# A change to a kernel

A Trainium2 kernel in raw Bass. Each change is traced through the code before it is run; then its result is given, and at the end why.

## The inputs

From the reference program:

~~~python
D_MODEL = 1024
BATCH = 1
SEQ = 512
DEPTH = 2
CTX_LEN = 256
GRID_W = 64
N_MIXERS = 4
GROUP_W = D_MODEL // N_MIXERS
D_MIX = GROUP_W * N_MIXERS
HEAD_DIM = 64
HG_DK = 64
HG_DV = 64
HG_HEADS = GROUP_W // HG_DV
HG_CHUNK = 64
GA_HEADS = GROUP_W // HEAD_DIM
GA_KV = GA_HEADS // 2
DF_V = 64
DF_QK = DF_V // 2
DF_HEADS = GROUP_W // DF_V
WN_HEADS = GROUP_W // HEAD_DIM
WN_KV = WN_HEADS // 2
WINDOW = 128
Q_BLOCK = 128
ROPE_THETA = 10000.0
LN_EPS = 1e-5
RMS_EPS = 1e-6
IN_WIDTHS = (
    HG_HEADS * HG_DK, HG_HEADS * HG_DV, HG_HEADS * HG_DK, HG_HEADS * HG_DK,
    GA_HEADS * HEAD_DIM, GA_KV * HEAD_DIM, GA_KV * HEAD_DIM,
    DF_HEADS * 2 * DF_QK, DF_HEADS * 2 * DF_QK, DF_HEADS * DF_V,
    WN_HEADS * HEAD_DIM, WN_KV * HEAD_DIM, WN_KV * HEAD_DIM,
    D_MIX,
)
IN_WIDTH = sum(IN_WIDTHS)
SPLIT_AT = tuple(int(v) for v in np.cumsum(IN_WIDTHS)[:-1])
DEPTH_2 = 1
MIX_W = D_MODEL // N_MIXERS
N_Q_HEADS = MIX_W // HEAD_DIM
N_KV_HEADS = 2
GMLP_GROUPS = 4
def setup_inputs(seed=0):
    out = dict(first_inputs(seed))
    for name, value in second_inputs(seed + 1).items():
        if name != "x":
            out[name + "_2"] = value
    return out
def setup_inputs(seed=0):
    import zlib
    import numpy as np
    out = dict(_drawn_inputs(seed))
    spreads = {}
    factors = {'ctx': 2.81,
     'b_ada': 4.551,
     'hg_lb_logits': 8.0,
     'hg_norm_g': 23.847,
     'ga_q_norm_g': 27.336,
     'ga_k_norm_g': 26.377,
     'df_lambda': 5.825,
     'df_subln_g': 35.593,
     'wn_sink': 64.0}
    for name, (base, spread) in spreads.items():
        noise = np.random.default_rng([zlib.crc32(name.encode()), seed]).standard_normal(out[name].shape)
        drawn = base * np.exp(spread * noise) if base else spread * noise
        out[name] = __import__('jax').numpy.asarray(drawn.astype(out[name].dtype))
    for name, factor in factors.items():
        out[name] = (out[name] * factor).astype(out[name].dtype)
    return out
~~~

## The kernel

This version passes the check below. Parts that the changes do not touch are left out, as marked.

~~~python
import math
from contextlib import ExitStack
import numpy as np
import concourse.bass as bass
from concourse import mybir
from concourse.alu_op_type import AluOpType as ALU
F32 = mybir.dt.float32
U8 = mybir.dt.uint8
I32 = mybir.dt.int32
F32R = mybir.dt.float32r
ACT = mybir.ActivationFunctionType
AX = mybir.AxisListType.X
P = 128
D = 1024
KT = D // P
SEQ, CTX = 512, 256
TOK = SEQ + CTX
LT, CT = SEQ // P, CTX // P
TT = LT + CT
DEPTH = 2
GRID_W = 64
# ... lines 22 to 58 left out
    def at(self, *name):
        assert name in self.value or not self.counted, name
        return self.sem, self.value.get(name, 1)
# ... lines 62 to 73 left out
    def at(self, *name):
        assert name in self.value or not self.counted, name
        return self.sem, self.value.get(name, 1)
# ... lines 77 to 97 left out
def alongside(main, n_main, filler, n_filler):
    done = 0
    for i, _ in enumerate(main):
        while done * n_main < (i + 1) * n_filler:
            if next(filler, None) is None:
# ... lines 103 to 106 left out
def run(stream):
    for _ in stream:
        pass
# ... lines 110 to 117 left out
def list_weights(ring, a):
# ... lines 119 to 129 left out
    for l in range(DEPTH):
# ... lines 131 to 141 left out
        rows(("g0", l), w, C_G, 512)
        rows(("g1", l), w, C_G + 512, 512)
# ... lines 144 to 158 left out
        for half in range(2):
# ... lines 160 to 173 left out
def build(nc, a, out):
    ctx = ExitStack()
    with ctx:
# ... lines 177 to 202 left out
        at = 0
# ... lines 204 to 208 left out
        R_HT, R_WORK, R_V, R_G, R_QK, R_RING, R_TMP = regions
# ... lines 210 to 230 left out
        def bank(b):
            return psum[:, b, :]
# ... lines 233 to 267 left out
        yt_hi = part(R_HT.start, KT * TOK).rearrange("p (k t) -> p k t", k=KT)
        yt_lo = parts(R_G.start, TT, D)
# ... lines 270 to 341 left out
        mm_done, turn_done = steps("products_by_pe"), steps("transposes_by_pe")
# ... lines 343 to 356 left out
        gate_act = steps("gate_rows_by_act")
        y_act, y_dve = steps("y_turned_by_act"), steps("y_turned_by_dve")
# ... lines 359 to 405 left out
        WIDTH = {"ai": 256, "b": 512, "c": 512, "cv": 256, "d": 512, "g0": 512, "g1": 512, "out0": 512, "out1": 512,
# ... lines 407 to 469 left out
        def head_before(l, k, i):
# ... lines 471 to 473 left out
            steps_ = attention_steps(l)
            k = [j for j in range(len(steps_)) if head_number(l, j) <= n][-1]
            kind, m, e = steps_[k]
# ... lines 477 to 494 left out
        def turn_banks(l):
            steps_, place = attention_steps(l), {}
            uses = [("q", 0)]
            for i in range(len(steps_) + 4):
                if i + 2 < len(steps_) and steps_[i + 2][2] == 0:
                    uses.append(("q", tile_number(l, i + 2)))
                if 0 <= i - 2 < len(steps_):
                    uses = uses + [("t", i - 2) + x for x in turns_of(l, i - 2)]
                if 0 <= i - 4 < len(steps_) and steps_[i - 4][2] == last_e(steps_[i - 4][0]):
# ... lines 504 to 552 left out
        def tensor_program(pe):
            free = {}
            def bank_free(b, steps_value):
                free[b] = steps_value
# ... lines 557 to 563 left out
            def keep_going(b, n):
                for _ in range(n):
                    pe.matmul(bank(b)[:, 0:P], ident[:], ident[:], start=True, stop=True)
# ... lines 567 to 570 left out
            def ada(parts_):
                for l, n in parts_:
# ... lines 573 to 581 left out
                    bank_free(0, [ada_act.at("row", l, n)])
# ... lines 583 to 585 left out
                    pe.wait_ge(*ada_act.at("row", l, n))
                    transposes(raw[n % 2], 4, b).then_inc(turn_done(("ada", l, n)), 1)
                    bank_free(b, [ada_dve.at("column", l, n)])
                    yield True
            def modulate(l, m, x_tile):
                if l == 0:
                    pe.wait_ge(*x_loads[m].at(m))
                for half in range(2):
# ... lines 594 to 596 left out
                    bank_free(b, [(h_dve if half and l == 0 else h_act).at("h", l, m)])
# ... lines 598 to 618 left out
            def scan_inputs(l, t):
                for name, s, t0, t1 in hg_tiles(l):
# ... lines 621 to 629 left out
                    bank_free(b, [scan_dve.at("q", l, t, s) if name == "q" else scan_act.at(name, l, t, s)])
            def scan(l, t):
                banks = scan_banks(l)
                def level_mm(level, keys, queries, evacuated):
                    for g in range(0, scan_groups(l), 2):
# ... lines 635 to 644 left out
                        for hh in range(2):
                            bank_free(banks["level", level, g + hh], [evacuated(g + hh)])
                def turn_rows_of(src, tiles, use, at_src=0):
# ... lines 648 to 652 left out
                    bank_free(b, [scan_act.at("rows", l, t, *use)])
                def make_states(use, sums):
# ... lines 655 to 657 left out
                    for i, terms in enumerate(sums):
                        for n, (row, s) in enumerate(terms):
                            mm = pe.matmul(bank(b)[:, i * P:(i + 1) * P], key_rows[:, row, :], v_a[:, s, t * P:(t + 1) * P], start=n == 0, stop=n == len(terms) - 1)
                    mm.then_inc(scan_mm(("state", l, t) + use), 1)
                    bank_free(b, [scan_act.at("state", l, t, *use)])
# ... lines 663 to 679 left out
                pe.wait_ge(*rows_act.at("row", "ai", l, TT - 1))
# ... lines 681 to 692 left out
                for j in range(last_q_of(l)):
# ... lines 694 to 700 left out
                    bank_free(b, [scan_act.at("o", l, t, j)])
                yield True
            def turn_keys(l, tag, m):
# ... lines 704 to 709 left out
                bank_free(b, [keys_act.at("k", tag, l, m)])
            def stream(l, t):
                tiles = stream_tiles(t)
                for p, (tag, m) in enumerate(tiles):
# ... lines 714 to 721 left out
                    bank_free(b, [rows_act.at("row", tag, l, m)])
# ... lines 723 to 729 left out
            def gate(l, n):
                tag = "g%d" % n
                for m in range(last_q_of(l)):
                    open_bank(0)
                    yield from product_pieces(tag, l, m, 0, h_t, m == last_q_of(l) - 1, m == 0)
                    bank_free(0, [gate_act.at("row", tag, l, m)])
# ... lines 736 to 739 left out
            def prepare(l, k, banks):
# ... lines 741 to 750 left out
                bank_free(b, [qt_act.at("q", l, n)])
            def scores(l, k):
# ... lines 753 to 774 left out
                for j in range(2):
                    bank_free(map_bank(l, k, j), [soft_act.at("p", l, k, j)])
            def turn_weights(l, k, which, banks):
                kind, m, e = attention_steps(l)[k]
                blocks = blocks_of(kind, m)
                for i, half in which:
# ... lines 781 to 787 left out
                    bank_free(b, [turn_read(l, k, i, half)])
            def sum_values(l, k):
# ... lines 790 to 798 left out
                    for half in range((len(blocks) + 2) // 3):
                        pe.wait_ge(*turn_read(l, k_, i, half))
                for x, (_, w, s) in enumerate(blocks):
                    for j, (k_, i, h) in enumerate(heads):
                        mm = pe.matmul(bank(b)[64 * j:64 * j + 64, u * P:(u + 1) * P], value(kind, s, h), head_turned(l, k_, i)[0:w, x * P:(x + 1) * P],
                                       start=x == 0, stop=x == len(blocks) - 1)
                mm.then_inc(att_mm(("v", l, k)), 1)
                if e == last_e(kind):
                    bank_free(b, [ot_act.at("o", l, tile_number(l, k))])
            def turn_heads(l, k, banks):
                n = tile_number(l, k)
                b = banks["o", n]
                open_bank(b)
                pe.wait_ge(*ot_act.at("o", l, n))
                transposes((heads_t_2 if l == 2 else heads_t)[:, n % 2, :], 2, b).then_inc(turn_done(("o", l, n)), 1)
                bank_free(b, [o_dve.at("o", l, n)])
            def attend(l):
                steps_, banks = attention_steps(l), turn_banks(l)
                prepare(l, 0, banks)
                for i in range(len(steps_) + 4):
                    if i + 2 < len(steps_) and steps_[i + 2][2] == 0:
                        prepare(l, i + 2, banks)
                    if l == 2 and i == 0:
                        open_bank(map_bank(l, 0, 0))
                        keep_going(map_bank(l, 0, 0), 4)
                    if i < len(steps_):
                        scores(l, i)
                    turns = turns_of(l, i - 2) if 0 <= i - 2 < len(steps_) else []
                    if turns:
                        turn_weights(l, i - 2, turns[0:2], banks)
                    if 0 <= i - 3 < len(steps_):
                        sum_values(l, i - 3)
                    if turns:
                        turn_weights(l, i - 2, turns[2:], banks)
                    if 0 <= i - 4 < len(steps_) and steps_[i - 4][2] == last_e(steps_[i - 4][0]):
                        turn_heads(l, i - 4, banks)
                    yield True
            def turn_y(l, m):
                for half in range(2):
# ... lines 838 to 845 stand in the diff
            def spread_gate(l, v):
                for half in range(2):
                    open_bank(2 + half)
                    pe.wait_ge(*bc_dve.at("diag", l, v, half))
                    pe.matmul(bank(2 + half), ones, diag[:, 4 * half:4 * half + 4, :].rearrange("p i n -> p (i n)"),
                              start=True, stop=True).then_inc(turn_done(("gate", l, v, half)), 1)
                    bank_free(2 + half, [bc_act.at("gate", l, v, half)])
            def out_tile(l, n, m, ks):
                last, tag, b = m == last_q_of(l) - 1, "out%d" % n, m % 4
                for k in ks:
                    hi, lo = out_parts(l, 4 * n + k // 2)
                    if m == 0 and k % 2 == 0:
                        pe.wait_ge(*lo_dve.at(out_key(l, 4 * n + k // 2)))
                    if n == 0 and k % 4 == 0:
                        pe.wait_ge(*y_dve.at("y", l, m, k // 4))
                    y_hi_, y_lo_ = yt_hi[:, k, m * P:(m + 1) * P], yt_lo[m][:, k * P:(k + 1) * P]
                    pe.matmul(bank(b), y_lo_, hi[:, k % 2, :], start=k == 0, stop=False)
                    pe.matmul(bank(b), y_hi_, lo[:, k % 2, :], start=False, stop=False)
                    mm = pe.matmul(bank(b), y_hi_, hi[:, k % 2, :], start=False, stop=k == KT - 1)
                    if last and k % 2:
                        mm.then_inc(mm_done(("weights", ring.number(tag, l, k // 2))), 1)
                    if not last and k == KT - 1:
# ... lines 868 to 879 stand in the diff
                    out_tile(l, 0, m, range(amid, KT))
                    bank_free(m % 4, [tail_dve.at("read", l, 0, m)])
                    if m < (2 if l < DEPTH - 1 else 1):
                        spread_gate(l, m)
                for m in range(last_q):
                    open_bank(m % 4)
                    out_tile(l, 1, m, range(KT))
                    bank_free(m % 4, [tail_dve.at("read", l, 1, m)])
                    if m >= 1 and l < DEPTH - 1:
                        pe.wait_ge(*tail_dve.at("z", l, m - 1))
                        modulate(l + 1, m - 1, z[:, m - 1, :])
            def layer(l):
                for t in range(2):
                    beside = stream(l, t)
                    for m in range(AHEAD):
                        if t == 0 and l == 0 and m + 2 < TT:
                            modulate(0, m + 2, stage_x[m + 2])
                        next(beside)
                        if t == 0 and l > 0 and m == 0:
                            pe.wait_ge(*tail_dve.at("z", l - 1, TT - 1))
                            modulate(l, TT - 1, z[:, TT - 1, :])
                    scan_inputs(l, t)
                    next(beside)
# ... lines 903 to 908 stand in the diff
                for m in range(LT):
                    for half in range(2):
                        b = turned_bank(which, m, half)
                        open_bank(b)
                        if half == 0:
                            keep_going(b, ((0, 14, 28, 4), (0, 13, 13, 4))[which][m])
                        pe.wait_ge(*rms_act.at("row", which, m))
                        transposes(raw[half], 4, b).then_inc(turn_done(("xn", which, m, half)), 1)
                        bank_free(b, [(rms_act, rms_dve)[half].at("xn", which, m)])
            def feature_mm(i, b):
                open_bank(b)
                pe.wait_ge(*lo_dve.at(("fm", i)))
                hi, lo = parts_2(("fm", i))
                if i == 2:
                    keep_going(b, 6)
                for k in range(KT):
                    if i == 2:
                        pe.wait_ge(*xlo_dve.at("x", k))
                    mm = product_3(bank(b)[:, 0:SEQ], hi[:, k, :], lo[:, k, :], x_hi[k], x_lo[k], k == 0, k == KT - 1)
                mm.then_inc(mm_done(("weights", ring.number("fm", i))), 1)
            def product_rows_2(tag, m):
                b, rows = m % 2, slice(m * P, (m + 1) * P)
                per = SLOT // WIDTH[tag]
                for k in range(KT):
                    key = (tag, 2, k // per)
                    if tag == "ng":
                        if m == 0 and k == 0:
                            pe.wait_ge(*ring.landed(*key))
                        w = ring.view(*key)[:, k, :]
                        pe.matmul(bank(b)[:, 0:P], x_lo[k][:, rows].bitcast(F32), w, start=k == 0, stop=False)
                        mm = pe.matmul(bank(b)[:, 0:P], x_hi[k][:, rows].bitcast(F32), w, start=False, stop=k == KT - 1)
                    else:
                        if m == 0 and k % per == 0:
                            pe.wait_ge(*lo_dve.at(key))
                        hi, lo = parts_2(key)
                        w_hi, w_lo = hi[:, k % per, :], lo[:, k % per, :]
                        dst = bank(b)[:, 0:WIDTH[tag]]
                        pe.matmul(dst, x_lo[k][:, rows], w_hi, start=k == 0, stop=False)
                        pe.matmul(dst, x_hi[k][:, rows], w_lo, start=False, stop=False)
# ... lines 948 to 952 left out
            def turn_rows(src, name, m):
                open_bank(4 + m % 2)
                transposes(src[:, m, :], 2, 4 + m % 2).then_inc(turn_done(("y2", name, m)), 1)
                bank_free(4 + m % 2, [yt_act.at("y2", name, m)])
            def later_2(due):
                p, what, m = due
                if what == "mix":
# ... lines 960 to 965 left out
                    bank_free(b, [row2_dve.at("mixed", m)])
# ... lines 967 to 969 left out
                elif what == "keys":
# ... lines 971 to 974 left out
                    bank_free(b, [keys_act.at("k2", m)])
                elif what == "conformer":
# ... lines 977 to 982 left out
                    bank_free(b, [row2_act.at("conformer", m)])
                elif what == "turn row":
                    pe.wait_ge(*row2_act.at("conformer silu", m))
                    turn_rows(y_row, "row", m)
            def compressed_2(p):
                if p == 3:
                    for i in range(2):
                        feature_mm(i, 6 + i)
                        bank_free(6 + i, [(fm_act, fm_dve)[i].at("read", i)])
                if p in (8, 12):
# ... lines 993 to 1002 left out
                    bank_free(b, [cmp_act.at("hidden", i)])
                if p in (9, 13):
# ... lines 1005 to 1010 left out
                    bank_free(b, [cmp_act.at("compressed", i)])
                if p == 11:
                    open_bank(2)
                    keep_going(2, 9)
                    pe.wait_ge(*cmp_dve.at("kc"))
                    pe.transpose(bank(2)[:, 0:N_CMP], kc_rows[0:N_CMP, :], ident[0:N_CMP, 0:N_CMP]).then_inc(turn_done(("kc",)), 1)
                    bank_free(2, [cmp_act.at("kc")])
            def rows_2():
                due = sorted(LATER_2)
                for p, (tag, m) in enumerate(ROWS2):
                    open_bank(m % 2)
                    product_rows_2(tag, m)
                    bank_free(m % 2, [row2_act.at("read", tag, m)])
# ... lines 1024 to 1029 left out
            def block_2_inputs():
# ... lines 1031 to 1033 left out
                bank_free(0, [rms_act.at("cols_b")])
                open_bank(1)
                pe.transpose(bank(1)[:, 0:32], rows_pe[0:32, :], ident[0:32, 0:32]).then_inc(turn_done(("cols_pe",)), 1)
                bank_free(1, [rms_act.at("cols_pe")])
# ... lines 1038 to 1040 left out
                bank_free(2, [rms_act.at("ws")])
                rms_turned(0)
                for n, i in enumerate(range(2, 12)):
                    feature_mm(i, n % 4)
                    bank_free(n % 4, [(fm_dve if i in (7, 9) else fm_act).at("read", i)])
                run(rows_2())
            def attend_2():
                run(attend(2))
# ... lines 1049 to 1055 left out
            def product_wide(keys, lhs_of, lhs_ready, done_by, name, together=1):
                def blocks_of_tile(m, numbers):
                    for n in numbers:
                        hi, lo = split_pair(keys[n])
                        l_hi, l_lo = lhs_of(n)
                        for half in range(2):
# ... lines 1062 to 1066 left out
                            if n == len(keys) - 1:
                                names = [(name, m, half)] + ([("read", keys[i]) for i in numbers] if (m, half) == (LT - 1, 1) else [])
                                mm.then_inc(mm_done(*names), 1)
                                bank_free(b, [done_by(m, half)])
                    return mm
                open_bank(0)
                keep_going(0, 8)
# ... lines 1074 to 1085 left out
            def mixing():
                for d in range(KT):
                    for n in range(4):
# ... lines 1089 to 1091 left out
                        if d == 0 and n == 0:
                            keep_going(b, 11)
# ... lines 1094 to 1097 left out
                        bank_free(b, [mix_act.at("sig", d, n)])
                    hi, lo = split_pair(("branch", d))
                    pe.wait_ge(*lo_dve.at(("branch", d)))
                    if d == 0:
                        open_bank(2)
                        keep_going(2, 9)
                        pe.wait_ge(*xlo_dve.at("y", KT - 1))
                    for n in range(4):
# ... lines 1106 to 1111 left out
                        bank_free(b, [mix_dve.at("product", d, n)])
                product_wide([("out2", k) for k in range(KT)], lambda k: (mixed_hi[k], mixed_lo[k]), lambda k: xlo_dve.at("mixed", k),
                             lambda m, half: add_dve.at("x", m, half), "out2", 2)
            def hidden_layer():
                rms_turned(1)
                for f in range(FT):
# ... lines 1118 to 1121 left out
                    if f == 0:
                        keep_going(b, 7)
# ... lines 1124 to 1128 left out
                    bank_free(b, [mlp_act.at("relu", f)])
# ... lines 1130 to 1132 left out
            bank_free(0, [setup_act.at("cols_a")])
            run(ada([(0, n) for n in range(4)]))
# ... lines 1135 to 1145 left out
        for m in range(LT):
# ... lines 1147 to 1151 left out
            LATER_2.append((2 * LT + 5 + m + m // 2, 0, "turn row", m))
            LATER_2.append((2 * LT + 4 + m + m // 2, 1, "keys", m))
        def scalar_program(act):
            def copy(dst, src):
                return act.activation(dst, src, ACT.Copy)
# ... lines 1157 to 1159 left out
            def ada(parts_):
                for p, (l, n) in enumerate(parts_):
# ... lines 1162 to 1166 left out
                    copy(raw[n % 2], bank(0)).then_inc(ada_act(("row", l, n)), 1)
# ... lines 1168 to 1256 left out
            def stream(l, t):
                tiles = stream_tiles(t)
                for p, (tag, m) in enumerate(tiles):
# ... lines 1260 to 1263 left out
                    if tag in ("ai", "cv"):
                        copy((v_a if tag == "ai" else v_c)[:, m, :], ps[:, 0:256]).then_inc(rows_act(("row", tag, l, m)), 1)
                    else:
# ... lines 1267 to 1276 left out
                        if tag != "c":
                            x.then_inc(rows_act(("raw", tag, l, m)), 1)
                            x = copy((v_b if tag == "b" else v_d)[:, m, :], ps[:, n:512])
                            x.then_inc(rows_act(("row", tag, l, m)), 1)
                        else:
                            x.then_inc(rows_act(("raw", tag, l, m), ("row", tag, l, m)), 1)
# ... lines 1283 to 1287 left out
            def gate(l, n):
                tag = "g%d" % n
                for m in range(last_q_of(l)):
# ... lines 1291 to 1293 left out
                    copy(gated[:, m, 512 * n:512 * n + 512], bank(0)).then_inc(gate_act(("row", tag, l, m)), 1)
# ... lines 1295 to 1310 left out
                col = stats[:, 8 * (k % 40):8 * (k % 40) + 8]
                if k >= 4:
                    act.wait_ge(*att_mm.at("t", l, k - 4, *turns_of(l, k - 4)[-1]))
                for j in range(2):
                    act.wait_ge(*soft_dve.at("max", l, k, j))
                    act.activation(weights_of(l, k)[:, j, lo:hi], score_map(l, k, j)[:, lo:hi], ACT.Exp, bias=col[:, j:j + 1], scale=1.0,
                                   accum_out=col[:, 2 + j:3 + j]).then_inc(soft_act(("p", l, k, j)), 1)
                if kind == "d":
                    for j, h in enumerate(heads_of(kind, e)):
                        x = act.activation(col[:, 6 + j:7 + j], sinks[:, h:h + 1], ACT.Exp, bias=col[:, j:j + 1])
                    x.then_inc(soft_act(("sink", l, k)), 1)
            def read_turned(l, k, which, banks):
                kind, m, e = attention_steps(l)[k]
                blocks = blocks_of(kind, m)
                for i, half in which:
                    n, w = len(blocks[3 * half:3 * half + 3]), blocks[3 * half][1]
                    act.wait_ge(*att_mm.at("t", l, k, i, half))
                    if head_before(l, k, i) is not None:
                        act.wait_ge(*att_mm.at("v", l, head_before(l, k, i)))
                    copy(head_turned(l, k, i)[0:w, 3 * half * P:(3 * half + n) * P], bank(banks["t", k, i, half])[0:w, 0:n * P]).then_inc(pt_act(("t", l, k, i, half)), 1)
            def read_heads(l, k):
                n = tile_number(l, k)
                act.wait_ge(*att_mm.at("v", l, k))
                if n >= 2:
                    act.wait_ge(*turn_done.at("o", l, n - 2))
                copy((heads_t_2 if l == 2 else heads_t)[:, n % 2, :], bank(sum_bank(l, k))[:, 0:256]).then_inc(ot_act(("o", l, n)), 1)
            def attend(l):
                steps_, banks = attention_steps(l), turn_banks(l)
                prepare(l, 0, banks)
                for i in range(len(steps_) + 4):
                    if i + 2 < len(steps_) and steps_[i + 2][2] == 0:
                        prepare(l, i + 2, banks)
                    turns = []
                    if 0 <= i - 2 < len(steps_):
                        turns = [x for x in turns_of(l, i - 2) if by_act(steps_[i - 2][0], *x)]
                        read_turned(l, i - 2, turns[0:1], banks)
                    if i < len(steps_):
                        exps(l, i)
                    if turns:
# ... lines 1350 to 1363 stand in the diff
                    act.wait_ge(*mm_done.at("weights", ring.number(*out_place_left(l, j))))
                copy(out_parts(l, j)[0], ring.view(*out_key(l, j))).then_inc(hi_act((out_key(l, j),)), 1)
            def spread_gate(l, v):
                for half in range(2):
                    act.wait_ge(*turn_done.at("gate", l, v, half))
# ... lines 1369 to 1384 stand in the diff
                        spread_gate(l, m)
                    if m < 2:
                        split_out(l, 4 + m)
                split_out(l, 6)
                split_out(l, 7)
                if l < DEPTH - 1:
                    for m in range(last_q):
                        modulate(l + 1, m)
            def layer(l):
                for t in range(2):
                    beside = stream(l, t)
                    for m in range(AHEAD):
                        if t == 0 and l == 0 and m + 2 < TT:
                            modulate(0, m + 2)
                        next(beside)
                    scan_inputs(l, t)
                    if t == 0:
                        act.wait_ge(*lam_dve.at("sums", l))
                        act.activation(lam[:, 2:4], lam[:, 0:2], ACT.Exp).then_inc(lam_act(("exp", l)), 1)
                    next(beside)
                    alongside(scan(l, t), 14, beside, beside_steps(l, t))
                    stage_end(1 + 3 * l + t)
                alongside(attend(l), len(attention_steps(l)) + 4, gate_and_ada(l), 4 * last_q_of(l) + (16 if l < DEPTH - 1 else 0))
                stage_end(3 + 3 * l)
                layer_end(l)
            def split_input_2(j):
                key = SPLIT_2[j]
                act.wait_ge(*ring.landed(*key))
                if block_before_2(j) is not None:
                    act.wait_ge(*mm_done.at("weights", ring.number(*block_before_2(j))))
                copy(parts_2(key)[0], ring.view(*key)).then_inc(hi_act((key,)), 1)
            def features():
                for n, i in enumerate(range(2, 12)):
                    c, ps = i % 2, bank(n % 4)[:, 0:SEQ]
                    act.wait_ge(*mm_done.at("weights", ring.number("fm", i)))
                    if i in (2, 4):
                        copy(z_pad[:, FM_C[i], CONV_K - 1:], ps).then_inc(fm_act(("read", i)), 1)
                    elif i in (3, 5):
                        if i == 5:
# ... lines 1424 to 1431 left out
            def later_2(due):
                p, what, m = due
                if what == "turn u" or what == "turn row":
                    name, pair = ("u", 0) if what == "turn u" else ("row", 2)
# ... lines 1436 to 1500 left out
            def normed_row(which, m):
# ... lines 1502 to 1504 left out
                act.activation(raw_row, z[:, m, :], ACT.Copy, scale=stats[:, ROOT + m:ROOT + m + 1]).then_inc(rms_act(("row", which, m)), 1)
# ... lines 1506 to 1519 left out
            def block_2_inputs():
# ... lines 1521 to 1544 left out
                run(rows_2())
            def attend_2():
                run(attend(2))
# ... lines 1548 to 1550 left out
            def split_weights(keys, n):
# ... lines 1552 to 1557 left out
                elif keys is SPLIT_MLP:
# ... lines 1559 to 1610 left out
            run(ada([(0, n) for n in range(4)]))
# ... lines 1612 to 1623 left out
        def vector_program(dve):
# ... lines 1625 to 1642 left out
            def rstd_column(v, scale, eps, r, tmp, job, *names):
# ... lines 1644 to 1649 left out
                for step in range(3):
# ... lines 1651 to 1653 left out
                    dve.scalar_tensor_tensor(r, tmp, 1.5, r, ALU.subtract, ALU.mult).then_inc(job(*(names if step == 2 else ())), 1)
# ... lines 1655 to 1838 left out
            def read_turned(l, k, which, banks):
                kind, m, e = attention_steps(l)[k]
                blocks = blocks_of(kind, m)
                for i, half in which:
                    n, w = len(blocks[3 * half:3 * half + 3]), blocks[3 * half][1]
                    dve.wait_ge(*att_mm.at("t", l, k, i, half))
                    if head_before(l, k, i) is not None:
# ... lines 1846 to 1862 left out
                if l < 2:
                    at_c = 256 * "bcd".index(kind)
                    dst = o_bcd[:, m, at_c:at_c + 256].rearrange("p (j u d) -> p u j d", j=2, u=2)
                    dve.tensor_tensor(dst, src, bc(by_place, 3, [P, 2, 2, HD]), ALU.mult).then_inc(o_dve(("o", l, n)), 1)
                    return
                branch = kind_number(kind)
                dve.tensor_tensor(rec, rec, gates[:, m, :].rearrange("p (h b) -> p b h", b=3)[:, branch, :], ALU.mult).then_inc(o_dve(), 1)
                dve.wait_ge(*o_dve.now())
                y = y_b[:, m, :].rearrange("p (j u d) -> p u j d", j=2, u=2)
                if branch == 0:
                    dve.tensor_tensor(y, src, bc(by_place, 3, [P, 2, 2, HD]), ALU.mult).then_inc(o_dve(("o", l, n)), 1)
                else:
                    part_ = t_cos[:, 0:256].rearrange("p (u j d) -> p u j d", u=2, j=2)
                    dve.tensor_tensor(part_, src, bc(by_place, 3, [P, 2, 2, HD]), ALU.mult).then_inc(o_dve(), 1)
                    dve.wait_ge(*o_dve.now())
                    dve.tensor_tensor(y, y, part_, ALU.add).then_inc(o_dve(("o", l, n)), 1)
            def head_norm(l, o, gain, scale, first):
                n_t = last_q_of(l)
                n = n_t * NH
                for m in range(n_t):
                    dve.wait_ge(*(first if m == 0 else norm_dve.now()))
                    dve.tensor_tensor(o_sq, o[:, m, :], o[:, m, :], ALU.mult).then_inc(norm_dve(), 1)
                    dve.wait_ge(*norm_dve.now())
                    dve.reduce_sum(stats_n[:, 0, m * NH:(m + 1) * NH], o_sq.rearrange("p (h d) -> p h d", d=HD), AX).then_inc(norm_dve(), 1)
                    yield True
                dve.wait_ge(*norm_dve.now())
                rstd(stats_n[:, 0, 0:n], 1.0 / HD, RMS_EPS, stats_n[:, 1, 0:n], stats_n[:, 2, 0:n], norm_dve)
                yield True
                for m in range(n_t):
                    o3 = o[:, m, :].rearrange("p (h d) -> p h d", d=HD)
                    dve.tensor_tensor(o3, o3, bc(stats_n[:, 1, m * NH:(m + 1) * NH], 2, [P, NH, HD]), ALU.mult).then_inc(norm_dve(), 1)
                    dve.wait_ge(*norm_dve.now())
                    dve.scalar_tensor_tensor(o3, o3, scale, bc(gain, 1, [P, NH, HD]), ALU.mult, ALU.mult).then_inc(norm_dve(), 1)
                    yield True
            def attend(l):
                steps_, banks = attention_steps(l), turn_banks(l)
                if l < 2:
                    dve.wait_ge(*lam_dve.at("lam", l))
                def chores():
# ... lines 1902 to 1907 stand in the diff
                        row_max(l, i)
                    if 1 <= i <= len(steps_):
# ... lines 1910 to 1934 stand in the diff
                dve.tensor_tensor(lo, ring.view(*out_key(l, j)), hi.bitcast(F32), ALU.subtract).then_inc(lo_dve((out_key(l, j),)), 1)
            def root_of_row(which, m):
                dve.wait_ge(*rms_act.at("squares", which, m))
                rstd_column(stats[:, SQUARES + m:SQUARES + m + 1], 1.0 / D, RMS_EPS, stats[:, ROOT + m:ROOT + m + 1], stats[:, ROOT_TMP + m:ROOT_TMP + m + 1],
                            rms_dve, ("root", which, m))
            def turned_row(which, m):
                dve.wait_ge(*turn_done.at("xn", which, m, 1))
                if m == 0:
                    dve.wait_ge(*rms_act.at("cols_b"))
                at_gain = (N1, N2)[which]
                dve.tensor_tensor((xn_a, xn_t)[which][:, 4:8, m * P:(m + 1) * P], bank(turned_bank(which, m, 1)).rearrange("p (j n) -> p j n", n=P),
                                  bc(cols_b[:, at_gain + 4:at_gain + 8], 2, [P, 4, P]), ALU.mult).then_inc(rms_dve(("xn", which, m)), 1)
            def mask_mixing():
                dve.wait_ge(*block2_loaded.at("all"))
                for g in range(4):
                    x = dve.tensor_tensor(ws[:, g, :], ws[:, g, :], tri, ALU.mult)
                x.then_inc(rms_dve(("ws",)), 1)
            def spread_gate(l, v):
                for half in range(2):
                    if v:
                        dve.wait_ge(*turn_done.at("gate", l, v - 1, half))
                    for j in range(4):
                        x = dve.tensor_scalar(diag[:, 4 * half + j, :], ident[:], ada_t[:, l, 16 + 4 * half + j, v:v + 1], None, ALU.mult)
# ... lines 1958 to 1972 stand in the diff
                    for m in range(last_q):
                        zz = z[:, m, 512 * n:512 * n + 512]
                        st = stats[:, 20 * m:20 * m + 20]
                        dve.wait_ge(*product_ready("out%d" % n, l, m, last_q - 1))
                        if n == 0 and m in (0, LT):
                            dve.wait_ge(*bc_act.at("gate", l, m // LT, 1))
                        if n == 0 and m == 0:
                            dve.wait_ge(*residual.at("all", l))
                        dve.tensor_tensor(zz, bank(m % 4), gate_bc[:, 0 if m < LT else 1, 512 * n:512 * n + 512], ALU.mult).then_inc(tail_dve(("read", l, n, m)), 1)
                        dve.wait_ge(*tail_dve.now())
                        dve.scalar_tensor_tensor(zz, xs[:, m, 512 * n:512 * n + 512], ALPHA, zz, ALU.mult, ALU.add).then_inc(tail_dve(), 1)
                        dve.wait_ge(*tail_dve.now())
                        dve.bn_stats(st[:, 6 * n:6 * n + 6], zz).then_inc(tail_dve(), 1)
                        if n == 1:
                            dve.wait_ge(*tail_dve.now())
                            dve.bn_aggr(st[:, 12:14], st[:, 0:12]).then_inc(tail_dve(), 1)
                            dve.wait_ge(*tail_dve.now())
                            rstd_column(st[:, 13:14], 1.0, LN_EPS, st[:, 14:15], st[:, 15:16], tail_dve)
                            dve.scalar_tensor_tensor(z[:, m, :], z[:, m, :], st[:, 12:13], ln_g, ALU.subtract, ALU.mult).then_inc(tail_dve(), 1)
                            dve.wait_ge(*tail_dve.now())
                            dve.scalar_tensor_tensor(z[:, m, :], z[:, m, :], st[:, 14:15], ln_b, ALU.mult, ALU.add).then_inc(tail_dve(("z", l, m)), 1)
                            if l == DEPTH - 1 and m >= 2:
                                turned_row(0, m - 2)
# ... lines 1996 to 2002 stand in the diff
                            split_out(l, 6)
                            split_out(l, 7)
                            if l == DEPTH - 1:
                                mask_mixing()
            def layer(l):
                lam_init = 0.8 - 0.6 * math.exp(-0.3 * l)
                dve.wait_ge(*gains.at("all", l))
                dve.tensor_scalar(neg_sinks[:], sinks[:], -1.0, None, ALU.mult).then_inc(lam_dve(), 1)
                dve.tensor_tensor(lam_rows[:, 0::2, :], lam_rows[:, 0::2, :], lam_rows[:, 1::2, :], ALU.mult).then_inc(lam_dve(), 1)
                dve.wait_ge(*lam_dve.now())
                dve.reduce_sum(lam[:, 0:2], lam_rows[:, 0::2, :], AX).then_inc(lam_dve(("sums", l)), 1)
                for t in range(2):
                    beside = stream(l, t)
                    for m in range(AHEAD):
                        if t == 0 and l == 0 and m + 2 < TT:
                            modulate(0, m + 2)
                        next(beside)
                    scan_inputs(l, t)
                    next(beside)
                    alongside(scan(l, t), 14, beside, beside_steps(l, t))
                    if t == 0:
                        dve.wait_ge(*lam_act.at("exp", l))
                        dve.tensor_tensor(lam[:, 4:5], lam[:, 3:4], lam[:, 2:3], ALU.subtract).then_inc(lam_dve(), 1)
                        dve.wait_ge(*lam_dve.now())
                        dve.tensor_scalar(lam[:, 5:6], lam[:, 4:5], -lam_init, None, ALU.add).then_inc(lam_dve(("lam", l)), 1)
                    stage_end(1 + 3 * l + t)
                alongside(attend(l), len(attention_steps(l)) + 4, gate_and_ada(l), 4 * last_q_of(l) + (16 if l < DEPTH - 1 else 0))
                stage_end(3 + 3 * l)
                layer_end(l)
            def split_input_2(j):
                key = SPLIT_2[j]
                hi, lo = parts_2(key)
                dve.wait_ge(*hi_act.at(key))
                dve.tensor_tensor(lo, ring.view(*key), hi.bitcast(F32), ALU.subtract).then_inc(lo_dve((key,)), 1)
            def layer_norm_pair(x, gain, offset, st, name):
                job = row2_dve
                for t in range(2):
                    dve.bn_stats(st[:, t, 0:6], x[:, t, :]).then_inc(job(), 1)
# ... lines 2041 to 2045 left out
                for t in range(2):
                    dve.tensor_scalar(x[:, t, :], x[:, t, :], st[:, t, 6:7], st[:, t, 8:9], ALU.subtract, ALU.mult).then_inc(job(), 1)
# ... lines 2048 to 2077 left out
            def causal_conv(dst, src, taps, w_at, bias, name):
                first = cols_b[:, w_at:w_at + 1]
                if bias is None:
# ... lines 2081 to 2099 left out
            def features(taps):
                for n, i in enumerate(range(2, 12)):
# ... lines 2102 to 2112 left out
                    for _ in range(0 if i < 4 else 6):
                        next(taps)
# ... lines 2115 to 2182 left out
            def attend_2():
                run(attend(2))
            def split_weights(keys, n):
# ... lines 2186 to 2190 left out
                dve.tensor_tensor(lo, ring.view(*key), hi.bitcast(F32), ALU.subtract).then_inc(lo_dve((key,)), 1)
            def split_data(hi, lo, src, *name):
                dve.wait_ge(*xhi_act.at(*name))
                return dve.tensor_tensor(lo, src, hi.bitcast(F32), ALU.subtract).then_inc(xlo_dve(name), 1)
# ... lines 2195 to 2258 left out
            dve.tensor_tensor(sm[:, 1, :], lg[:, 0, :], sm[:, 0, :], ALU.subtract).then_inc(setup_dve(), 1)
            dve.tensor_tensor(sm[:, 2, :], lg[:, 1, :], sm[:, 0, :], ALU.subtract).then_inc(setup_dve(("shifted",)), 1)
# ... lines 2261 to 2269 left out
            run(ada([(0, n) for n in range(4)]))
# ... lines 2271 to 2281 left out
        def pool_program(pool):
# ... lines 2283 to 2323 left out
            def gate_y(l, m):
                pool.wait_ge(*gy_act.at("silu", l, m))
                pool.tensor_tensor(gated[:, m, 0:256], gated[:, m, 0:256], o_a[:, m, :], ALU.mult).then_inc(gy_pool(), 1)
                pool.tensor_tensor(gated[:, m, 256:D], gated[:, m, 256:D], o_bcd[:, m, :], ALU.mult).then_inc(gy_pool(("y", l, m)), 1)
            def layer(l):
# ... lines 2329 to 2345 left out
                for m in range(1, last_q_of(l)):
                    gate_y(l, m)
# ... lines 2348 to 2407 left out
def shape_constants():
# ... lines 2409 to 2417 left out
    row, col = (t // GRID_W).astype(f), (t % GRID_W).astype(f)
    for dim in (HD, DQ):
        axis = dim // 2
        inv = (f(10000.0) ** (-np.arange(0, axis, 2, dtype=f) / f(axis))).astype(f)
        ar, ac = row[:, None] * inv, col[:, None] * inv
# ... lines 2423 to 2447 left out
~~~

## The check

Each version is built for the chip and then run in the instruction-level simulator with its race detector on. The run must end, and the outputs must be finite and agree with the reference within bounds. A version can fail by a data race, a semaphore race, a deadlock, NaN or inf, wrong values, a read of memory that it has not written, or a refusal by the build. The simulator fills memory that was never written with NaN and refuses most reads of bytes that still belong to an earlier tile.

## Change 1, to the kernel above

~~~diff
--- before.py
+++ after.py
@@ -838,8 +838,6 @@
                     b = 4 + (2 * m + half) % 4
                     open_bank(b)
                     if half == 0:
-                        if m == 0:
-                            keep_going(b, 12)
                         pe.wait_ge(*(gy_pool if m else gy_dve).at("y", l, m))
                     transposes(gated[:, m, half * 512:half * 512 + 512], 4, b).then_inc(turn_done(("y", l, m, half)), 1)
                     bank_free(b, [y_dve.at("y", l, m, half)])
@@ -868,12 +866,13 @@
                         mm.then_inc(mm_done(("tile", tag, l, m)), 1)
             def layer_end(l):
                 last_q = last_q_of(l)
-                turn_y(l, 0)
+                for half in range(2):
+                    bank_free(4 + half, [y_dve.at("y", l, 0, half)])
                 for m in range(last_q):
                     amid = 4 if m == 0 else 2
                     open_bank(m % 4)
                     if m == 0:
-                        keep_going(m, 3)
+                        keep_going(m, 10)
                     out_tile(l, 0, m, range(amid))
                     if m + 1 < last_q:
                         turn_y(l, m + 1)
@@ -903,6 +902,7 @@
                     alongside(scan(l, t), 14, beside, beside_steps(l, t))
                     stage_end(1 + 3 * l + t)
                 alongside(attend(l), len(attention_steps(l)) + 4, gate_and_ada(l), 4 * last_q_of(l) + (16 if l < DEPTH - 1 else 0))
+                turn_y(l, 0)
                 stage_end(3 + 3 * l)
                 layer_end(l)
             def rms_turned(which):
@@ -1350,14 +1350,17 @@
                         read_turned(l, i - 2, turns[1:], banks)
                     if 0 <= i - 3 < len(steps_) and steps_[i - 3][2] == last_e(steps_[i - 3][0]):
                         read_heads(l, i - 3)
+                    if l < 2 and len(steps_) - 1 <= i < len(steps_) + 2:
+                        gate_y(l, i - len(steps_) + 1)
                     yield True
             def gate_y(l, m):
+                act.wait_ge(*gate_act.at("row", "g0", l, m))
+                act.wait_ge(*gate_act.at("row", "g1", l, m))
                 act.activation(gated[:, m, :], gated[:, m, :], ACT.Silu).then_inc(gy_act(("silu", l, m)), 1)
-            def turn_y(l, m):
-                for half in range(2):
-                    act.wait_ge(*turn_done.at("y", l, m, half))
-                    copy(yt_hi[:, 4 * half:4 * half + 4, m * P:(m + 1) * P],
-                         bank(4 + (2 * m + half) % 4).rearrange("p (j n) -> p j n", n=P)).then_inc(y_act(("y", l, m, half)), 1)
+            def turn_half(l, m, half):
+                act.wait_ge(*turn_done.at("y", l, m, half))
+                copy(yt_hi[:, 4 * half:4 * half + 4, m * P:(m + 1) * P],
+                     bank(4 + (2 * m + half) % 4).rearrange("p (j n) -> p j n", n=P)).then_inc(y_act(("y", l, m, half)), 1)
             def split_out(l, j):
                 act.wait_ge(*ring.landed(*out_key(l, j)))
                 if out_place_left(l, j) is not None:
@@ -1369,16 +1372,15 @@
                     copy(gate_bc[:, v, half * 512:half * 512 + 512], bank(2 + half)).then_inc(bc_act(("gate", l, v, half)), 1)
             def layer_end(l):
                 last_q = last_q_of(l)
-                gate_y(l, 0)
-                split_out(l, 0)
-                gate_y(l, 1)
-                turn_y(l, 0)
-                for j in range(1, 4):
-                    split_out(l, j)
-                gate_y(l, 2)
+                for half in range(2):
+                    turn_half(l, 0, half)
+                    split_out(l, half)
+                split_out(l, 2)
+                split_out(l, 3)
                 for m in range(last_q):
                     if m + 1 < last_q:
-                        turn_y(l, m + 1)
+                        turn_half(l, m + 1, 0)
+                        turn_half(l, m + 1, 1)
                     if m + 3 < last_q:
                         gate_y(l, m + 3)
                     if m < (2 if l < DEPTH - 1 else 1):
@@ -1902,6 +1904,8 @@
                     last_q = last_q_of(l)
                     yield from head_norm(l, o_bcd[:, 0:last_q, 256:512], gain_df[:], 0.2 + 0.6 * math.exp(-0.3 * l), o_dve.at("o", l, last_q - 1))
                     yield from head_norm(l, o_a[:, 0:last_q, :], gain_hg[:], 1.0, norm_dve.now())
+                    gate_y(l, 0)
+                    yield True
                 todo = None
                 for i in range(len(steps_) + 4):
                     if i < len(steps_):
@@ -1910,25 +1914,25 @@
                         settle(l, i - 1)
                     if 0 <= i - 2 < len(steps_):
                         read_turned(l, i - 2, [x for x in turns_of(l, i - 2) if not by_act(steps_[i - 2][0], *x)], banks)
+                    if todo is not None and i == len(steps_) + 3:
+                        run(todo)
                     if 0 <= i - 4 < len(steps_) and steps_[i - 4][2] == last_e(steps_[i - 4][0]):
                         place_heads(l, i - 4, banks)
                         if steps_[i - 4][0] == "c" and steps_[i - 4][1] == last_q_of(l) - 1:
                             todo = chores()
                     if todo is not None:
                         next(todo, None)
+                        if i % 3 == 0:
+                            next(todo, None)
                     yield True
-                if todo is not None:
-                    run(todo)
             def gate_y(l, m):
                 dve.wait_ge(*gy_act.at("silu", l, m))
                 dve.tensor_tensor(gated[:, m, 0:256], gated[:, m, 0:256], o_a[:, m, :], ALU.mult).then_inc(gy_dve(), 1)
                 dve.tensor_tensor(gated[:, m, 256:D], gated[:, m, 256:D], o_bcd[:, m, :], ALU.mult).then_inc(gy_dve(("y", l, m)), 1)
-            def turn_y(l, m):
-                for half in range(2):
-                    at = (2 * m + half) % 4
-                    dve.wait_ge(*y_act.at("y", l, m, half))
-                    dve.tensor_tensor(yt_lo[m][:, half * 512:half * 512 + 512].rearrange("p (j n) -> p j n", n=P), bank(4 + at).rearrange("p (j n) -> p j n", n=P),
-                                      yt_hi[:, 4 * half:4 * half + 4, m * P:(m + 1) * P].bitcast(F32), ALU.subtract).then_inc(y_dve(("y", l, m, half)), 1)
+            def turn_half(l, m, half):
+                dve.wait_ge(*y_act.at("y", l, m, half))
+                dve.tensor_tensor(yt_lo[m][:, half * 512:half * 512 + 512].rearrange("p (j n) -> p j n", n=P), bank(4 + (2 * m + half) % 4).rearrange("p (j n) -> p j n", n=P),
+                                  yt_hi[:, 4 * half:4 * half + 4, m * P:(m + 1) * P].bitcast(F32), ALU.subtract).then_inc(y_dve(("y", l, m, half)), 1)
             def split_out(l, j):
                 hi, lo = out_parts(l, j)
                 dve.wait_ge(*hi_act.at(out_key(l, j)))
@@ -1958,15 +1962,15 @@
                     x.then_inc(bc_dve(("diag", l, v, half)), 1)
             def layer_end(l):
                 last_q = last_q_of(l)
-                gate_y(l, 0)
-                split_out(l, 0)
-                turn_y(l, 0)
-                split_out(l, 1)
+                for half in range(2):
+                    turn_half(l, 0, half)
+                    split_out(l, half)
                 split_out(l, 2)
                 split_out(l, 3)
                 dve.memset(ones, 1.0).then_inc(bc_dve(), 1)
                 spread_gate(l, 0)
-                turn_y(l, 1)
+                turn_half(l, 1, 0)
+                turn_half(l, 1, 1)
                 if l < DEPTH - 1:
                     spread_gate(l, 1)
                 for n in range(2):
@@ -1996,7 +2000,8 @@
                             if l == DEPTH - 1 and m >= 1:
                                 root_of_row(0, m - 1)
                         elif m + 2 < last_q:
-                            turn_y(l, m + 2)
+                            turn_half(l, m + 2, 0)
+                            turn_half(l, m + 2, 1)
                             if m < 2:
                                 split_out(l, 4 + m)
                         elif m == last_q - 1:
~~~

### Trace

1. The hunks, in order.
- PE `turn_y`: `keep_going(b, 12)` for m = 0 removed (bank 4).
- PE `layer_end`: `turn_y(l, 0)` replaced by `bank_free(4 + half, ...)`; `keep_going(m, 3)` becomes 10 (bank 0).
- PE `layer`: `turn_y(l, 0)` now stands before `stage_end(3 + 3 * l)`.
- ACT `attend`: `gate_y` for rows 0, 1, 2 at i = S-1, S, S+1, with S = `len(steps_)`. `gate_y` gains two waits on `gate_act`. `turn_y` becomes `turn_half`.
- ACT `layer_end`: `gate_y` 0 to 2 removed, `turn_half` and `split_out` interleaved.
- DVE `chores`: `gate_y(l, 0)` appended (`gated`, `o_a`, `o_bcd`, `gy_dve`).
- DVE `attend`: `run(todo)` moves to i = S+3, ahead of `place_heads`; a second `next(todo)` when i % 3 == 0. `turn_y` becomes `turn_half`.
- DVE `layer_end` and tail: `gate_y(l, 0)` removed, calls renamed.

2. Removed PE fillers. `keep_going` holds no wait and no increment, so no wait leaves with the removed block. The ten matmuls in bank 0 follow `open_bank(0)`, and `out_tile` then starts with `start=k == 0`. Nothing changes in the data.

3. Can ACT wait for a gate row that it issues later itself? `alongside` runs filler while `done * n_main < (i + 1) * n_filler`, with `n_main` = S+4 and `n_filler` = 4·last_q + 16 for l = 0 (40 with last_q = TT = 6), 4·last_q for l = 1 (16 with last_q = LT = 4).
- When the body of trip i = S-1 runs, ceil((S-1)·n_filler/(S+4)) filler steps are done.
- The latest row needed is ("row", "g1", l, m), for m = 0, 1, 2 at i = S-1, S, S+1.
- S and the order inside `gate_and_ada` are left out.
- The shortfall is about 5·n_filler/(S+4) steps. For S = 24 and l = 1 it is 2 steps at i = S-1 (14 of 16 done) and 1 at i = S+1. With four steps per row, g1 row 0 ends at step 4 and row 2 at step 12, so both are issued in time. No cycle follows from printed lines.

4. `gated` rows under the early Silu. The row is written by `copy(gated[:, m, 512 * n:512 * n + 512], bank(0)).then_inc(gate_act(("row", tag, l, m)), 1)`. The two new waits cover both halves before the in-place `ACT.Silu`. The DVE reader keeps `dve.wait_ge(*gy_act.at("silu", l, m))`. That pair is ordered.

5. Does DVE stall on Silu row 0 in a cycle? With the extra `next`, `chores` may reach `gate_y(l, 0)` before i = S-1. It has 2·(2·last_q+1) steps ahead: 26 for l = 0 and 18 for l = 1, at 4/3 steps a trip. ACT reaches i = S-1 only after `exps` of earlier steps, which wait on `soft_dve.at("max", l, k, j)`. If DVE blocks at trip i0 < S-2, `row_max` of later steps is never issued and ACT never reaches its Silu. `chores` starts at the last "c" tile; the number of steps after it is left out, so the trip is not countable. For l = 1, 19 steps need about 14 trips. Four tiles of kind "d" at two steps each plus the four tail trips leave fewer than that, since the start is itself four trips late. The suspicion stays unproven.

6. What orders DVE `gate_y(l, 0)` after the norms? The last instruction of `head_norm` is `dve.scalar_tensor_tensor(o3, o3, scale, ...).then_inc(norm_dve(), 1)`, followed by `yield True` and no wait.
- In the second call `o3` walks `o_a[:, m, :]` for m = 0 to n_t-1.
- The second loop has `dve.wait_ge(*norm_dve.now())` after the first multiply of each m. The count at m = 1 includes the scaling of m = 0, so the write of `o_a[:, 0, :]` has completed before the chores end.
- The same holds for `o_bcd[:, 0, 256:512]`, covered by `first` = `norm_dve.now()` of the second call.
- The unwaited last write is row n_t-1, which `gate_y(l, 0)` does not read. Rows 1 onward are read by the pool, whose waits ahead of its `gate_y` loop are left out.

7. The other columns of `o_bcd[:, 0, :]`. They are written in `place_heads` by `dve.tensor_tensor(dst, src, ...).then_inc(o_dve(("o", l, n)), 1)` at `at_c = 256 * "bcd".index(kind)`: b at 0, c at 256, d at 512.
- `gate_y` reads `o_bcd[:, m, :]`, all 768 columns.
- Before the change `stage_end(3 + 3 * l)` stood between these writes and the read. Now `gate_y` runs inside `attend` with one wait only, on `gy_act`.
- Columns 0:256 and 512:768 of row 0: the wait `o_dve.at("o", l, last_q - 1)` names tile number last_q-1, the last "c" tile if "c" is numbered first. Then the b and d tiles come after it and that wait covers neither.
- The Trainium skill, VectorE: DVE Perf Modes, states that the DRAIN after every DVE op does not make a same-engine read after write safe, and that a semaphore does.
- Is there another path? The head of `place_heads` is left out. The l = 2 branch waits on `o_dve.now()`; for l < 2 the printed path returns with no such wait.
- Through other engines: PE `turn_heads` does `bank_free(b, [o_dve.at("o", l, n)])`, so a later `open_bank(b)` waits for that tile's placement. Row 0 tiles are placed early in their kind, and later tiles reuse the turn banks. DVE then waits on later PE results in `read_turned` and `place_heads`. This chain orders the row 0 writes before the read at the end of `attend`, provided the bank is reused, which `turn_banks` cycles through many uses after tile m = 0.

8. PE `turn_y(l, 0)` before the stage end, banks 4 and 5. `open_bank(4)` uses the `free` entry left by `attend`, so the transposes wait for the last readers. The wait `gy_dve.at("y", l, 0)` is met at DVE trip S+3 at the latest. `run(todo)` precedes the last `place_heads`, which needs PE `turn_heads` of trip S+3, issued before `turn_y`. No cycle arises. If bank 4 or 5 holds the last "o" tile, `open_bank` waits for `o_dve`, which DVE reaches without `turn_y`.

9. Does the bank entry deadlock the stage end? `turn_y` leaves `y_dve.at("y", l, 0, half)` in `free`, an event after the stage end. The body of `stage_end` is left out. The added `bank_free(4 + half, ...)` in `layer_end` restores the entries for banks 4 + 0 and 4 + 1, which match `4 + (2 * m + half) % 4` at m = 0. Bank 4 is reused at m = 2 (4 + 4 % 4) and waits for that read.

10. Early Silu and the pool. `pool.wait_ge(*gy_act.at("silu", l, m))` for m = 1, 2 was met only after ACT passed its stage end. It is now met inside `attend`. Pool reads `o_a[:, m, :]` and `o_bcd[:, m, :]`, which the DVE norms write inside `attend`. Whether the pool has its own stage wait before `for m in range(1, last_q_of(l))` lies in lines left out, so the printed lines neither prove nor close this race.

11. `turn_half` on ACT and DVE. The writes to `yt_hi` and `yt_lo` remain in `layer_end`, after the stage end. DVE waits on `y_act`, so ACT and DVE never read bank 4 or 5 together. PE `out_tile` waits for `lo_dve` of parts 0 to 3 and `y_dve` halves 0 and 1; all are issued without needing PE work later than `turn_y(l, 0)`. `turn_half(l, 1, 0)` needs PE `turn_y(l, 1)`, issued after k = 0 to 3, which need only half 0 and parts 0, 1.

12. Weighing. No fault is certain from the printed lines. The open risks, in order, are the pool's early read (step 10), DVE's read of `o_bcd[:, 0, :]` (step 7) and a stall on Silu (steps 3, 5). The riskiest printed access is DVE `gate_y(l, 0)`, closed by `dve.wait_ge(*norm_dve.now())` in `head_norm` and by `bank_free(b, [o_dve.at("o", l, n)])`. The forecast is a pass, with a data race as the likeliest alternative.

Verdict before the run: it passes the check (chance of passing: 60 in 100).

### Result

The version deadlocked.

~~~text
DeadlockException: Deadlock detected!
simulate(): machine quiescent with 16 timeline(s) still parked — deadlock:
  Core 0: DVE waits for ACT, ACT waits for DVE.
  Core 0: DVE is stuck at I-14862 (TensorTensor, kernel.py:1930): y_gated_by_act (Sem150) is 0 and must be >= 1. ACT I-11226 (Activation, kernel.py:1359) would add 1, but comes 8 i
~~~

## Trying a fix

Step 5 found it: DVE's I-14862 is `gate_y(l, 0)` in `chores`, with Sem150 at 0 against 1; ACT's I-11226 is the Silu, reached only after maxima DVE still owes. The cut message hides ACT's wait. The read must follow the last `row_max`; trip S+3 does.

~~~diff
--- before.py
+++ after.py
@@ -1905,6 +1905,4 @@
                     yield from head_norm(l, o_bcd[:, 0:last_q, 256:512], gain_df[:], 0.2 + 0.6 * math.exp(-0.3 * l), o_dve.at("o", l, last_q - 1))
                     yield from head_norm(l, o_a[:, 0:last_q, :], gain_hg[:], 1.0, norm_dve.now())
-                    gate_y(l, 0)
-                    yield True
                 todo = None
                 for i in range(len(steps_) + 4):
@@ -1917,4 +1915,5 @@
                     if todo is not None and i == len(steps_) + 3:
                         run(todo)
+                        gate_y(l, 0)
                     if 0 <= i - 4 < len(steps_) and steps_[i - 4][2] == last_e(steps_[i - 4][0]):
                         place_heads(l, i - 4, banks)
~~~

At trip S+3 DVE has issued every `row_max` and `settle`, so ACT can reach the Silu of trip S-1, and the gate still precedes the last `place_heads`. Norms and gate keep their order. The deadlock may have hidden the pool's early read of step 10 or an uncovered read of `o_bcd[:, 0, :]` from step 7; both rest partly on left-out lines. A pass is more likely than either race. Chance of passing: 72 in 100.

The patched version passed the check.

The pass confirms the cure: with `gate_y(l, 0)` behind `run(todo)`, DVE has issued every `row_max` before it waits for the Silu, and neither race that the forecast feared was reported. It was not run on a chip. The patch gives up the gate product's place among the paced chores, but leaves it inside `attend`. The printed lines show no second place to mend.

## Why change 1 failed

The Trainium skill, PSUM — Partial Sum Buffer, gives the rule: the ScalarE and VectorE queues are strict FIFO, so a blocked wait holds back all later work of its engine. A chip would hang too. Before the change DVE met this wait in `layer_end`, after `attend`, when no maximum was left for it to issue.

The trace in hindsight. Step 5 named the right cycle and then dropped it. It counted trips only for l = 1 and assumed that only "Four tiles of kind "d" at two steps each" follow the last "c" tile. Step 7 conditionally took "c" as numbered first, with "b" and "d" after it, which doubles the remaining steps.

For l = 0, `head_norm` yields 13 times a call, so the 27th `next` runs the gate. With two steps for each of the twelve "b" and "d" tiles (inferred, not run), `chores` starts at trip S-21, likely a multiple of 3. Twenty trips plus seven extras give 27 at trip S-2.

Step 5's bound "i0 < S-2" is off by one: a block at S-2 already withholds `row_max` of step S-1. Step 7 placed the read "at the end of `attend`", and step 12 ranked the stall last; neither follows once the trip is counted. Step 8 said that the wait on `gy_dve.at("y", l, 0)` is met at DVE trip S+3 at the latest; in the failing run it is never met, because DVE parks before that increment.

The two reads that steps 7 and 10 suspected of a race remain in the patched version, the pool's unchanged and DVE's later. The race detector reported neither.

To carry over. When a cross-engine wait moves into background work that is paced by `next` calls inside a pipelined loop, count for every layer the trip at which it is issued. Check that the producer does not first need work that the waiting engine issues after that wait, on the same trip or a later one.
